# A change to a kernel

A Trainium2 kernel in raw Bass. Each change is traced through the code before it is run; then its result is given, and at the end why.

## The inputs

From the reference program:

~~~python
D_MODEL = 1024
BATCH = 1
SEQ = 256
DEPTH = 2
HEAD_DIM = 64
BRANCH_WIDTH = D_MODEL
N_BRANCH = 3
SSM_INNER = BRANCH_WIDTH
SSM_HEAD_DIM = 64
SSM_HEADS = SSM_INNER // SSM_HEAD_DIM
SSM_GROUPS = 4
SSM_HEADS_PER_GROUP = SSM_HEADS // SSM_GROUPS
SSM_STATE = 128
SSM_CONV_DIM = SSM_INNER + 2 * SSM_GROUPS * SSM_STATE
CONV_WIDTH = 4
SSD_CHUNK = 128
SWA_HEADS = BRANCH_WIDTH // HEAD_DIM
SWA_KV_HEADS = 4
SWA_GROUP = SWA_HEADS // SWA_KV_HEADS
SWA_WINDOW = 128
SWA_BLOCK = 128
FOX_HEADS = BRANCH_WIDTH // HEAD_DIM
FOX_BLOCK = 128
ROPE_THETA = 10000.0
NORM_EPS = 1e-6
IN_SIZES = (SSM_CONV_DIM, SSM_INNER, SSM_HEADS,
            SWA_HEADS * HEAD_DIM, SWA_KV_HEADS * HEAD_DIM, SWA_KV_HEADS * HEAD_DIM, BRANCH_WIDTH,
            FOX_HEADS * HEAD_DIM, FOX_HEADS * HEAD_DIM, FOX_HEADS * HEAD_DIM, FOX_HEADS, BRANCH_WIDTH,
            N_BRANCH * D_MODEL)
N_IN = sum(IN_SIZES)
DEPTH_2 = 1
MEM_LEN = 256
SSM_WIDTH = 512
SSM_GROUP = 16
SSM_STATE_2 = 64
def setup_inputs(seed=0):
    out = dict(first_inputs(seed))
    for name, value in second_inputs(seed + 1).items():
        if name != "x":
            out[name + "_2"] = value
    return out
def setup_inputs(seed=0):
    import zlib
    import numpy as np
    out = dict(_drawn_inputs(seed))
    spreads = {}
    factors = {'sinks': 3.731,
     'g_mem_2': 8.0,
     'lam_re_2': 64.0,
     'log_dt_2': 173.504,
     'c_im_2': 28.816,
     'g_q_2': 26.126,
     'g_k_2': 35.378,
     'g_qm_2': 6.594,
     'g_km_2': 7.961,
     'b_group_2': 52.976,
     'b_expert_2': 36.951,
     'lam_im_2': 8.0,
     'b_re_2': 8.0,
     'b_im_2': 8.0,
     'c_re_2': 8.0,
     'w_glu_2': 4.385,
     'g_ffn_2': 6.909}
    for name, (base, spread) in spreads.items():
        noise = np.random.default_rng([zlib.crc32(name.encode()), seed]).standard_normal(out[name].shape)
        drawn = base * np.exp(spread * noise) if base else spread * noise
        out[name] = __import__('jax').numpy.asarray(drawn.astype(out[name].dtype))
    for name, factor in factors.items():
        out[name] = (out[name] * factor).astype(out[name].dtype)
    return out
~~~

## The kernel

This version passes the check below. Parts that the changes do not touch are left out, as marked.

~~~python
from contextlib import ExitStack
from dataclasses import dataclass
import itertools
import numpy as np
import concourse.bass as bass
from concourse import mybir
F32 = mybir.dt.float32
F32R = mybir.dt.float32r
BF16 = mybir.dt.bfloat16
I32 = mybir.dt.int32
ALU = mybir.AluOpType
ACT = mybir.ActivationFunctionType
AX = mybir.AxisListType.X
ADD, SUB, MUL, MAX, MIN = ALU.add, ALU.subtract, ALU.mult, ALU.max, ALU.min
P = 128
D = 1024
S = 256
T = S // P
# ... lines 19 to 26 left out
PK = 2
CH = 512
# ... lines 29 to 43 left out
EXP, FF = 32, 512
NGRP, EPG = 4, 8
BLOCK_RANK = [0, 0, 1, 1, 2, 3, 4, 5, 6, 2] + list(range(7, EXP))
BLOCK_SKIP = [0, P, 0, P, 0, 0, 0, 0, 0, P] + [0] * (EXP - 7)
BLOCKS = len(BLOCK_RANK)
PAIRED = [min(S, 2 * S // (r + 1)) - skip <= P // 2 for r, skip in zip(BLOCK_RANK, BLOCK_SKIP)]
SLOTS = 2 * S
SLOT_QUARTERS = SLOTS // 256
LAST_START = [SLOTS - (P // 2 if paired else P) for paired in PAIRED]
UNITS_OF = 12
N_UNITS = UNITS_OF * BLOCKS
RING, LOOK = 8, 6
FIRST_FILLS = [0, 2, 1, 4, 3, 6, 5, 7]
SKIP = 1048576.0
# ... lines 58 to 69 left out
    for _ in range(head):
# ... lines 71 to 77 left out
    for _ in main:
        pass
def run(steps):
    for _ in steps:
# ... lines 82 to 85 left out
        for _ in range(pieces):
            next(main)
    for _ in main:
        pass
def idle(n):
    for _ in range(n):
# ... lines 92 to 97 left out
    def __call__(self, sem, by=1):
        self.n[sem.name] = self.n.get(sem.name, 0) + by
        return self.n[sem.name]
class Own:
    def __init__(self, engine, sem):
        self.engine, self.sem, self.n = engine, sem, {}
        self.last = None
    def did(self, inst, sem=None, value=None):
        sem = self.sem if sem is None else sem
        if value is None:
            value = self.n.get(sem.name, 0) + 1
        self.n[sem.name] = value
        inst.then_inc(sem, 1)
        self.last = (sem, value)
    def prev(self):
        sem, value = self.last
        self.engine.wait_ge(sem, value)
class Banks:
    def __init__(self, slots):
        self.slots, self.at = slots, 0
    def turn(self):
        self.at += 1
        return self.slots[(self.at - 1) % len(self.slots)]
# ... lines 121 to 152 left out
def build(nc, d, out):
    ctx = ExitStack()
    with ctx:
        starts = {}
        def sb(name, cols, dt=F32):
            starts[name] = -(-nc.sbuf_base // 32) * 32
            return ctx.enter_context(nc.sbuf_tensor(name, [P, cols], dt))
        def over_tile(name, cols, tile, skip=0, dt=F32R):
            return nc.alloc_sbuf_tensor_at(name, [P, cols], dt, offset=starts[tile] + 4 * skip)
        def sem(name):
            return ctx.enter_context(nc.semaphore(name))
        own_act, own_dve, own_pool = sem("act"), sem("dve"), sem("pool")
        in_ident, in_consts, in_cols, in_rows, in_mem, in_pos = (sem("in_" + n) for n in ("ident", "consts", "cols", "rows", "mem", "pos"))
        in_x = [sem(f"in_x{i}") for i in range(2)]
        in_rows2, in_final, in_glu, in_router, stored = (sem(n) for n in ("in_rows2", "in_final", "in_glu", "in_router", "stored"))
# ... lines 168 to 173 left out
        full = [sem(f"full{i}") for i in range(8)]
        drained = [sem(f"drained{i}") for i in range(8)]
# ... lines 176 to 186 left out
        turns_made, turned_abs, table_made = sem("turns_made"), sem("turned_abs"), sem("table_made")
        quarter_scaled, quarter_used, x_final = sem("quarter_scaled"), sem("quarter_used"), sem("x_final")
        in_moe = [sem(f"in_moe{i}") for i in range(6)]
        m_hi, m_lo, m_used = sem("m_hi_made"), sem("m_lo_made"), sem("m_used")
# ... lines 191 to 196 stand in the diff
        small_cols = sb("small_cols", d["cols"].shape[1])
        x_t = sb("x", T * D)
        h_hi, h_lo = sb("h_hi", KD * S, F32R), sb("h_lo", KD * S, F32R)
        y_hi, y_lo = sb("y_hi", KD * S, F32R), sb("y_lo", KD * S, F32R)
        merged = sb("merged", T * D)
        R = [sb(f"r{i}", T * D) for i in range(11)]
# ... lines 203 to 208 left out
        scratch = [sb(f"scratch{i}", CH) for i in range(4)]
# ... lines 210 to 214 left out
        bank_all = ctx.enter_context(nc.psum_tensor("bank", [P, 8 * CH], F32))
        banks = [bank_all[:, i * CH:(i + 1) * CH] for i in range(8)]
        ident, upto, ones_gt = consts[:, 0:128], consts[:, 128:256], consts[:, 256:512]
# ... lines 218 to 225 left out
        x3, m3 = tok(x_t[:, :]), tok(merged[:, :])
# ... lines 227 to 266 left out
        top1, top2, hot1, hot2, tot, key_1, key_2 = stat(T), stat(T), stat(T * EPG), stat(T * EPG), stat(T), stat(T), stat(T)
# ... lines 268 to 433 left out
        ht = [tok(over_tile(f"ht_{n}", T * D, f"r{2 + i}")[:, :]) for i, n in enumerate(("hi", "lo"))]
        xs = tuple(by_k(over_tile(f"xs_{n}", KD * SLOTS, f"r{4 + 2 * j}")[:, :], KD) for j, n in enumerate(("hi", "lo")))
# ... lines 436 to 443 left out
        hid = [R[1][:, i * FF:(i + 1) * FF] for i in range(2)]
        def apart(ap, k):
            return ap.rearrange("p (c k) -> p k c", k=k)
        hid_t = [(over_tile(f"hid_hi{i}", FF, "r1", D + i * FF), over_tile(f"hid_lo{i}", FF, "r0", i * FF)) for i in range(2)]
# ... lines 448 to 453 stand in the diff
        y_out = [merged[:, i * D:(i + 1) * D] for i in range(2)]
        slots = over_tile("slots", T * SLOTS, "scratch0")[:, :].rearrange("p (t s) -> p t s", t=T)
        router = by_k(R[1][:, 0:KD * (NGRP + EXP)], KD)
        gain_row = R[1][:, D:2 * D]
# ... lines 458 to 466 left out
        position = bias_rows[1][:, 240:244]
        start_f, before, beyond = (bias_rows[1][:, 248 + 36 * i:248 + 36 * i + BLOCKS] for i in range(3))
        key_col, rank_col, count_col, offset_col = (bias_rows[1][0:EXP, 460 + i:461 + i] for i in range(4))
        expert_i = bias_rows[1][:, 464:464 + BLOCKS].bitcast(I32)
        offset_all, count_all = (bias_rows[0][:, c:c + BLOCKS] for c in (304, 172))
        order_cols = scratch[2][0:EXP, 0:EXP + 3 * BLOCKS]
        ahead, ahead_count = scratch[2][0:EXP, 160:192], scratch[2][0:EXP, 192:224]
        position_i = bias_rows[1][:, 376:380].bitcast(I32)
# ... lines 475 to 477 left out
        counting = consts[:, CH:2 * CH]
# ... lines 479 to 481 left out
        def halves(n):
            hi, lo = w_halves[n % 4]
            _, cols, k = pieces[n]
            return tuple(a[:, 0:k * cols].rearrange("p (k n) -> p k n", k=k) for a in (hi, lo))
        def raw_of(n):
            c = (n % 6) * PK * CH
            _, cols, k = pieces[n]
            return w_raw[:, c:c + k * cols].rearrange("p (k n) -> p k n", k=k)
        acc, used_at, last_pv = {}, {}, {}
# ... lines 491 to 500 left out
        def tensor_program(e):
# ... lines 502 to 505 left out
            def take(ring, key):
                b = ring.turn()
                uses[b] += 1
                if uses[b] > 1:
                    e.wait_ge(drained[b], uses[b] - 1)
                acc[key] = (b, uses[b])
                return b, banks[b]
            def await_drained(key):
                b, n = acc[key]
                e.wait_ge(drained[b], n)
            def transposes(key, blocks, width=4, first=0):
                for g, b0 in enumerate(range(0, len(blocks), width), first):
# ... lines 518 to 520 left out
                    done.then_inc(full[b], 1)
# ... lines 522 to 562 left out
            def dense(chunks):
                for c in chunks:
# ... lines 565 to 569 left out
                    if c.out == "turned":
# ... lines 571 to 574 left out
                        done.then_inc(full[b], 1)
# ... lines 576 to 578 left out
                    if c.whole:
                        mine = []
                        for i in range(T * c.n_k // PK):
# ... lines 582 to 592 left out
                            if k0 + PK == c.n_k:
                                done.then_inc(full[b], 1)
# ... lines 595 to 608 left out
                    for k0 in range(0, c.n_k, c.pk):
# ... lines 610 to 614 left out
                        ends = k0 + PK == c.n_k
# ... lines 616 to 627 left out
            def attention(tag, units, heads, dv, keys_of, products, rest, v_of, p_buf, pT_buf):
                per_bank = min(CH // dv, heads)
                filled = {}
                for i in range(len(units) + 2):
                    if i < len(units):
# ... lines 633 to 635 left out
                        last = [products(h0 + j, t, got[j][1][:, 0:keys], not rest) for j in range(2)]
                        for added in rest:
                            last = [added(h0 + j, t, got[j][1][:, 0:keys]) for j in range(2)]
# ... lines 639 to 808 left out
            def sparse():
# ... lines 810 to 814 left out
                for t in range(T):
                    for par in range(2):
# ... lines 817 to 820 left out
                        done.then_inc(full[b], 1)
# ... lines 822 to 841 left out
            def ssm():
# ... lines 843 to 845 left out
                def inputs(u):
                    k, j2 = divmod(u, 2)
                    e.wait_ge(in_b[k % 2], 32 * (k // 2 + 1))
                    for w in range(2):
# ... lines 850 to 852 left out
                        done.then_inc(full[b], 1)
                def outputs(k):
# ... lines 855 to 861 left out
                    done.then_inc(full[b], 1)
# ... lines 863 to 875 left out
                for k in range(0, 4, 2):
# ... lines 877 to 880 left out
                    done.then_inc(full[b], 1)
# ... lines 882 to 886 left out
            def route_quarter(q):
# ... lines 888 to 894 left out
                if q == 3:
                    done.then_inc(full[b], 1)
# ... lines 897 to 907 left out
            def moe():
                gate_up, down, turned, chosen_banks, misc = Banks([0, 1]), Banks([2, 3]), Banks([4]), Banks([5, 6]), Banks([7])
# ... lines 910 to 921 left out
                e.matmul(bank[0:EXP, 3 * EXP:3 * EXP + 1], m1, ones_bf[:, 0:1], start=False, stop=True).then_inc(full[b], 1)
                e.wait_ge(order_in, 4)
                b, bank = take(turned, ("order",))
                e.matmul(bank[:, 0:EXP + 3 * BLOCKS], ones[0:EXP, :], order_cols, start=True, stop=True).then_inc(full[b], 1)
                def select(q, f, ring=chosen_banks):
# ... lines 927 to 932 left out
                    done.then_inc(full[b], 1)
                def turn_hidden(x):
                    await_drained(("up", x))
                    b, bank = take(turned, ("gate_t" if PAIRED[x] else "hid", x))
                    if PAIRED[x]:
                        await_drained(("gate", x))
                        for j, rows_of in enumerate((gate_rows[x % 2], up_rows[x % 2])):
                            if j:
                                done.then_inc(full[b], 1)
                                b, bank = take(chosen_banks, ("up_t", x))
                            for k in range(4):
                                done = e.transpose(bank[:, k * P:(k + 1) * P], rows_of[:, k * P:(k + 1) * P], ident)
                    else:
                        for k in range(4):
                            done = e.transpose(bank[:, k * P:(k + 1) * P], hid[x % 2][:, k * P:(k + 1) * P], ident)
                    done.then_inc(full[b], 1)
                e.wait_ge(slots_ready, 1)
                e.wait_ge(ht_hi_made, 2 * T)
                early = Banks([5, 6, 2, 3, 4, 0, 1])
                for n, f in enumerate(FIRST_FILLS):
                    if n == 2:
                        e.wait_ge(ht_lo_made, 2 * T)
                    select(0, f, early)
                for x in range(BLOCKS + 1):
                    for i in range(units_in(x)):
# ... lines 958 to 963 stand in the diff
                            for f in range(2 * i, 2 * i + 2):
                                await_drained(("xs", 0, f))
                        if 0 < x < BLOCKS and i == 0:
                            e.wait_ge(window_hi, x)
                            e.wait_ge(window_lo, x)
                        if i == units_in(x) - 4 and x:
                            await_drained(("up_t" if PAIRED[x - 1] else "hid", x - 1))
                            got = [take(down, ("down", x - 1, n)) for n in range(2)]
                        if whole_unit(u):
# ... lines 973 to 975 left out
                            for n, (b, bank) in enumerate(got):
                                done = e.matmul(bank[0:P // 2, :], hid_whole[(x - 1) % 2][:, k * P // 2:(k + 1) * P // 2],
                                                raw[:, n * CH:(n + 1) * CH], start=k == 0, stop=k == 3)
                        else:
                            e.wait_ge(m_lo, halved_before[u] + 1)
                            hi, lo = unit_halves(halved_before[u])
                            if x < BLOCKS and i < 8:
                                for j in range(2):
                                    k, cols = 2 * (i % 4) + j, slice(j * FF, (j + 1) * FF)
                                    if PAIRED[x]:
                                        both_halves = windows[x % 2][0][:, k, :]
                                        e.matmul(bank_up[:, :], both_halves, hi[:, cols], start=k == 0, stop=False)
                                        done = e.matmul(bank_up[:, :], both_halves, lo[:, cols], start=False, stop=k == KD - 1)
                                    else:
                                        done = product(bank_up[:, :], tuple(a[:, k, :] for a in stationary(x)), (hi[:, cols], lo[:, cols]), k == 0, k == KD - 1)
                            else:
                                k = i % 4
                                for n, (b, bank) in enumerate(got):
# ... lines 994 to 1000 left out
                                                   (hi[:, n * CH:(n + 1) * CH], lo[:, n * CH:(n + 1) * CH]), k == 0, k == 3)
                        done.then_inc(m_used, 1)
                        if i in fill_steps(x):
                            f = 2 * x + fill_steps(x).index(i)
# ... lines 1005 to 1010 stand in the diff
                e.wait_ge(masks_made, 1)
                weave(dense(L[l]["mamba"]), mamba(l), n_pieces(L[l]["mamba"]), MAMBA)
                weave(dense(L[l]["window"]), window(l), n_pieces(L[l]["window"]), WINDOW)
                weave(dense(L[l]["forget"]), forget(l), n_pieces(L[l]["forget"]), FORGET)
                if l < LAYERS - 1:
                    weave(dense(L[l]["last"]), next_norm(l + 1), n_pieces(L[l]["last"]), NEXT)
                else:
                    weave(dense(L[l]["last"]), prepare(), n_pieces(L[l]["last"]), PREPARE)
# ... lines 1019 to 1025 left out
            weave(dense(e2["last"]), bridge(), n_pieces(e2["last"]), BRIDGE)
            moe()
        @block.vector
        def vector_program(v):
# ... lines 1030 to 1032 left out
            def await_full(key):
                b, n = acc[key]
                v.wait_ge(full[b], n)
                return b, n, banks[b]
            def await_drained(key):
                b, n = acc[key]
                v.wait_ge(drained[b], n)
            def tt(out_, a, b, op, sem=None, value=None):
                o.did(v.tensor_tensor(out_, a, b, op), sem, value)
            def ts(out_, a, s1, s2, op0, op1=None, sem=None, value=None):
                o.did(v.tensor_scalar(out_, a, s1, s2, op0) if op1 is None else v.tensor_scalar(out_, a, s1, s2, op0, op1), sem, value)
            def stt(out_, a, s1, b, op0, op1, sem=None, value=None):
                o.did(v.scalar_tensor_tensor(out_, a, s1, b, op0, op1), sem, value)
# ... lines 1046 to 1069 left out
            def split_half(s, half):
                for j in range(T):
# ... lines 1072 to 1075 left out
                    tt(by_k(scratch[2 + j][:, :], 4), by_k(bank[:, :], 4), bc(small_cols[:, s.col0 + 4 * half:s.col0 + 4 * half + 4], P), MUL, drained[b], n)
# ... lines 1077 to 1092 left out
            def do_split(s):
# ... lines 1094 to 1100 left out
                if s.col0 is None:
                    for g, (hi, lo), k in groups:
                        b, n, bank = await_full(("split", s.tag, g))
                        v.wait_ge(half_made, nx(half_made))
                        tt(lo, by_k(bank[:, 0:w * P], w), hi.bitcast(F32), SUB, drained[b], n)
                    return
                for g in range(len(groups) + 1):
                    if g < len(groups):
# ... lines 1109 to 1112 left out
                        tt(by_k(scratch[2 + g % 2][:, 0:w * P], w), by_k(bank[:, 0:w * P], w), bc(small_cols[:, s.col0 + k:s.col0 + k + w], P), MUL, drained[b], n)
# ... lines 1114 to 1117 left out
            def evict(c, tiles):
                for t in tiles if c.out != "turned" else ():
                    if c.out == "silu":
# ... lines 1121 to 1124 left out
                        stt(c.dst(t), e_t[:, 0:c.n], 1.0, bank[:, 0:c.n], ADD, MUL, drained[b], n)
                    elif c.out == "branch" and c.whole:
# ... lines 1127 to 1129 left out
                        if c.first:
                            stt(c.dst(t), g, 1.0, bank[:, :], ADD, MUL, drained[b], n)
                        else:
                            stt(g, g, 1.0, bank[:, :], ADD, MUL, drained[b], n)
                            o.prev()
                            tt(c.dst(t), c.dst(t), g, ADD, merged_ready)
                    elif c.out == "branch":
                        await_drained(((c.name[0], "gate", c.name[2]), t))
                        b, n, bank = await_full((c.name, t))
                        if c.first:
                            stt(c.dst(t), scratch[2 + t][:, :], 1.0, bank[:, :], ADD, MUL, drained[b], n)
                        else:
                            stt(scratch[2 + t][:, :], scratch[2 + t][:, :], 1.0, bank[:, :], ADD, MUL, drained[b], n)
                            o.prev()
                            tt(c.dst(t), c.dst(t), scratch[2 + t][:, :], ADD, merged_ready)
                    elif c.out == "residual":
# ... lines 1146 to 1148 left out
                        else:
                            stt(c.dst(t), bank[:, :], 0.5, c.dst(t), MUL, ADD, drained[b], n)
# ... lines 1151 to 1459 left out
            def table(half):
# ... lines 1461 to 1470 left out
                for i in range(2):
                    cols = slice(i * D, (i + 1) * D)
# ... lines 1473 to 1574 left out
            def ssm():
# ... lines 1576 to 1613 left out
                def skip(k):
                    b, n, bank = await_full(("ys", k))
                    dcol = small_cols[:, COLS2["d_skip"] + k:COLS2["d_skip"] + k + 1]
                    stt(ysT[:, k, :], uT[:, k, :], dcol, bank[:, 0:S], MUL, ADD, drained[b], n)
# ... lines 1618 to 1659 left out
            def gain_quarter(q):
                half, t = QUARTERS[q]
                await_drained((("out2", half), t))
                cols = slice(half * CH, (half + 1) * CH)
# ... lines 1664 to 1677 left out
            def route():
# ... lines 1679 to 1686 left out
                for t in range(T):
                    stt(lg3[:, t, :], lv[:, t, 0:NGRP], r[:, t:t + 1], b_grp, MUL, ADD)
                    stt(le3[:, t, :], lv[:, t, NGRP:NGRP + EXP], r[:, t:t + 1], b_exp, MUL, ADD, *((drained[b], n) if t == T - 1 else ()))
# ... lines 1690 to 1730 left out
                ts(order_cols[:, 0:EXP], ident[0:EXP, 0:EXP], offset_col, None, MUL, sem=order_in)
# ... lines 1732 to 1737 left out
                tt(tok(place), tok(bank[:, 0:T * EXP]), offset.unsqueeze(1).to_broadcast([P, T, EXP]), ADD, drained[b], n)
                tt(count_all, by_rank[:, EXP + BLOCKS:EXP + 2 * BLOCKS], block_skip, SUB)
                tt(offset_all, by_rank[:, EXP + 2 * BLOCKS:EXP + 3 * BLOCKS], block_skip, ADD, drained[bo], no)
# ... lines 1741 to 1747 left out
            def slots_of(q):
                cols = slice(q * 256, (q + 1) * 256)
                for t in range(T):
                    ts(slots[:, t, cols], counting[:, cols], position[:, t:t + 1], None, ALU.is_equal)
                o.prev()
                for t in range(T):
                    stt(slots[:, t, cols], counting[:, cols], position[:, T + t:T + t + 1], slots[:, t, cols].bitcast(F32), ALU.is_equal, ADD,
                        slots_ready if t == T - 1 else None)
            def starts():
                tt(start_f, offset_all, block_last, MIN)
                o.prev()
                o.did(v.tensor_copy(start_i, start_f), starts_ready)
                tt(before, offset_all, start_f, SUB)
                o.prev()
                tt(beyond, before, count_all, ADD)
                o.prev()
                ts(before, before, lane, SKIP, ALU.is_gt, MUL)
                ts(beyond, beyond, lane, SKIP, ALU.is_le, MUL)
                o.prev()
# ... lines 1767 to 1773 stand in the diff
                v.wait_ge(ht_hi_made, q + 1)
                stt(dst[1], src, row_r[:, t:t + 1], dst[0].bitcast(F32), MUL, SUB, ht_lo_made)
            def weights():
                tt(tok(lg), tok(lg), bc(g_gate, NGRP), SUB, soft_in)
                tt(top2, top2, top1, SUB, soft_in)
# ... lines 1779 to 1781 left out
                ts(tot, top2, 1.0, None, ADD)
# ... lines 1783 to 1785 left out
                o.did(v.reciprocal(top1, tot))
                o.prev()
                tt(top2, top2, top1, MUL)
# ... lines 1789 to 1794 left out
            def move_window(x):
# ... lines 1796 to 1800 left out
                if x >= 2:
                    v.wait_ge(m_used, first_unit(x - 2) + 8)
                v.tensor_copy(window_parts(x)[1], xs[1][:, :, bass.DynSlice(start, SLOTS - LAST_START[x])]).then_inc(window_lo, 1)
            def moe():
# ... lines 1805 to 1822 left out
                for x in range(BLOCKS + 1):
                    for i in range(units_in(x)):
                        u = first_unit(x) + i
                        y = x if i == 8 else 0 if (x, i) == (1, 0) else None
                        if y is not None and y < BLOCKS:
# ... lines 1828 to 1830 left out
                            v.wait_ge(m_used, first_unit(y) + 8)
                            if PAIRED[y]:
                                o.did(v.tensor_copy(by_k(up_rows[y % 2], 4), apart(banks[bu][:, :], 4)), drained[bu], nu)
                            else:
                                tt(by_k(hid[y % 2], 4), apart(banks[bu][:, :], 4), by_k(hid[y % 2], 4), MUL, drained[bu], nu)
                        if x and i == (3 if x < BLOCKS else 0):
# ... lines 1837 to 1851 left out
                            else:
                                tt(lo[:, :], bank[:, :], hi[:, :].bitcast(F32), SUB, drained[b], n)
                        for n in halves_due(u):
                            low_half(n)
                        if halves_of and (i == 5 or x == BLOCKS):
                            at, whole, part = halves_of.pop()
                            v.wait_ge(hid_product, sum(PAIRED[:at]))
                            tt(part[1], whole[:, P:2 * P], part[0].bitcast(F32), SUB, hid_halves)
                        if late and late[0][0] <= u:
                            fill(*late.pop(0)[1])
                        if i in fill_steps(x):
                            f = 2 * x + fill_steps(x).index(i)
                            if f % 2:
                                late.append((u + 1, (1, f)))
                        if i == (8 if x else 4) and x + 1 < BLOCKS:
# ... lines 1867 to 1882 stand in the diff
                    split_half(L[l]["h"], 0)
                yield
                split_half(L[l]["h"], 1)
                row_factor()
                yield
                if l == 0:
# ... lines 1889 to 1893 left out
                    o.did(v.tensor_copy(idbf[:, :], ident), masks_made)
                    v.wait_ge(gates_hi, 1)
                    tt(gates_half[1], gates_raw, gates_half[0].bitcast(F32), SUB, gates_lo)
# ... lines 1897 to 1926 left out
        def scalar_program(a):
# ... lines 1928 to 1931 left out
            def await_full(key):
                b, n = acc[key]
                a.wait_ge(full[b], n)
                return b, banks[b]
            def await_drained(key):
                b, n = acc[key]
                a.wait_ge(drained[b], n)
            def feed(upto):
                while n_fed[0] <= min(upto, n_halved - 1):
# ... lines 1941 to 1945 left out
                    a.copy(halves(n)[0], raw_of(n)).then_inc(w_hi, 1)
# ... lines 1947 to 1961 left out
            def split_half(s, half):
                for j in range(T):
                    await_drained(("split", s.tag, 2 * half + j))
                    a.copy(s.pair[0][:, 4 * half:4 * half + 4, j * P:(j + 1) * P], by_k(scratch[2 + j][:, :], 4)).then_inc(half_made, 1)
            def do_split(s):
                w = width_of(s)
                if s.whole:
                    for g, (dst,), k in groups_of(s) if s.col0 is None else ():
                        b, bank = await_full(("split", s.tag, g))
                        if s.scale is None:
                            a.copy(dst, by_k(bank[:, 0:w * P], w)).then_inc(drained[b], 1)
# ... lines 1973 to 1975 left out
                for g, (hi, lo), k in groups_of(s):
                    if s.col0 is None:
                        b, bank = await_full(("split", s.tag, g))
                        a.copy(hi, by_k(bank[:, 0:w * P], w)).then_inc(half_made, 1)
                    else:
                        await_drained(("split", s.tag, g))
                        a.copy(hi, by_k(scratch[2 + g % 2][:, 0:w * P], w)).then_inc(half_made, 1)
            def evict(c, tiles):
                if c.out == "turned":
# ... lines 1985 to 1987 left out
                    a.copy(c.dst, bank[0:c.n, 0:S]).then_inc(drained[b], 1)
                    return
                for t in tiles:
                    if c.out == "plain":
                        b, bank = await_full((c.name, t))
                        if c.whole:
                            a.copy(c.dst(t), bank[:, 0:c.n]).then_inc(drained[b], 1)
# ... lines 1995 to 1997 left out
                    elif c.out == "silu":
# ... lines 1999 to 2001 left out
                        a.activation(scratch[len(silus) % 2][:, 0:c.n], bank[:, 0:c.n], ACT.Tanh, scale=row_h[:, t:t + 1]).then_inc(tanh_made, 1)
# ... lines 2003 to 2006 left out
                    elif c.out == "gate":
# ... lines 2008 to 2012 left out
                        a.activation(scratch[2 + t][:, :], bank[:, :], ACT.Tanh, scale=row_h[:, t:t + 1]).then_inc(drained[b], 1)
# ... lines 2014 to 2036 left out
            def copy_out(key, dst):
                b, bank = await_full(key)
                a.copy(dst, bank).then_inc(drained[b], 1)
            def copy_blocks(key, yT_, n_k):
                w = min(4, n_k)
                for g in range(T * n_k // w):
                    t, k = divmod(g * w, n_k)
                    b, bank = await_full(key + (g,))
                    a.copy(yT_[:, k:k + w, t * P:(t + 1) * P], by_k(bank[:, 0:w * P], w)).then_inc(drained[b], 1)
# ... lines 2046 to 2120 left out
            def window(l):
                b, bank = await_full(("inv", l, 0))
                a.copy(inverse, bank[0:3, 0:S]).then_inc(drained[b], 1)
# ... lines 2124 to 2196 left out
            def fill(q, f):
                b, bank = await_full(("xs", q, f))
                a.copy(xs[0][:, f:f + 2, q * 256:(q + 1) * 256], by_k(bank[:, :], 2)).then_inc(drained[b], 1)
            def move_window(x):
# ... lines 2201 to 2205 left out
                if x >= 2:
                    a.wait_ge(m_used, first_unit(x - 2) + 8)
                a.copy(window_parts(x)[0], xs[0][:, :, bass.DynSlice(start, SLOTS - LAST_START[x])]).then_inc(window_hi, 1)
            def high_half(n):
                u = halved_units[n]
                a.wait_ge(in_moe[load_of(u)[0]], 16 * (load_of(u)[1] + 1))
                if n >= RING:
                    a.wait_ge(m_used, halved_units[n - RING] + 1)
                elif n == 0:
                    await_full(("router",))
                a.copy(unit_halves(n)[0], unit_raw(u)).then_inc(m_hi, 1)
            def copy_quarter(q):
                half, t = QUARTERS[q]
                b, bank = await_full(("split", "ffn", q))
                a.copy(h_all[:, 4 * half:4 * half + 4, t * P:(t + 1) * P], by_k(bank[:, :], 4)).then_inc(drained[b], 1)
# ... lines 2221 to 2239 left out
            def moe():
# ... lines 2241 to 2251 left out
                for x in range(BLOCKS + 1):
                    for i in range(units_in(x)):
                        u = first_unit(x) + i
                        if i == 0 and x >= 2:
                            a.wait_ge(m_used, u)
                            if x >= 4:
                                a.wait_ge(scattered[x % 2], 16 * (x // 2 - 1))
                            for n in range(2):
                                b, _ = acc[("down", x - 2, n)]
                                rows_of = P // 2 if PAIRED[x - 2] else P
                                a.copy(y_out[x % 2][0:rows_of, n * CH:(n + 1) * CH], banks[b][0:rows_of, :]).then_inc(drained[b], 1)
                        if x and i == (3 if x < BLOCKS else 0):
# ... lines 2264 to 2266 left out
                            else:
                                b, bank = await_full(("hid", x - 1))
                                a.copy(hid_t[(x - 1) % 2][0][:, :], bank[:, :]).then_inc(hid_hi_made, 1)
                        for n in halves_due(u):
                            high_half(n)
                        if x and PAIRED[x - 1] and i == (4 if x < BLOCKS else 0):
                            a.wait_ge(hid_done, sum(PAIRED[:x]))
                            a.copy(hid_part[(x - 1) % 2][0], hid_whole[(x - 1) % 2][:, P:2 * P]).then_inc(hid_product, 1)
# ... lines 2275 to 2282 left out
                        if x < BLOCKS and i == 5:
                            b, n = acc[("gate", x)]
                            a.wait_ge(m_used, first_unit(x) + 4)
                            if PAIRED[x]:
                                a.copy(by_k(gate_rows[x % 2], 4), apart(banks[b][:, :], 4)).then_inc(drained[b], 1)
                            else:
                                a.activation(by_k(hid[x % 2], 4), apart(banks[b][:, :], 4), ACT.Silu).then_inc(drained[b], 1)
# ... lines 2290 to 2299 stand in the diff
                    a.wait_ge(in_x[0], 16 * T)
                yield
                split_half(L[l]["h"], 1)
                if l == 0:
                    squares(x3, normed, 0)
# ... lines 2305 to 2308 left out
                squares(x3, normed, 1).then_inc(squares_summed, 1)
                a.wait_ge(factor_made, l + 1)
                yield
                if l == 0:
                    a.wait_ge(in_gates, 16 * LAYERS)
                    a.copy(gates_half[0], gates_raw).then_inc(gates_hi, 1)
# ... lines 2315 to 2344 left out
        def pool_program(g):
# ... lines 2346 to 2367 left out
            def scale_quarter(k):
# ... lines 2369 to 2378 left out
                g.tensor_tensor(c0, c0, tmc[1], SUB)
# ... lines 2380 to 2383 left out
            def braided():
                g.wait_ge(bias_used, sum(c.bias is not None for e in L for c in e["forget"] + e["last"]))
                for k in range(4):
                    scale_quarter(k)
            def store_rows(x):
                if x == 0:
                    g.wait_ge(rows_ready, 1)
                for key in (("down", x, 0), ("down", x, 1)):
                    b, n = acc[key]
                    g.wait_ge(drained[b], n)
                n = P // 2 if PAIRED[x] else P
                g.indirect_dma_start(d["y_rows"][:, :], bass.IndirectOffsetOnAxis(ap=row_i[0:n, x:x + 1], axis=0), y_out[x % 2][0:n, :], None,
# ... lines 2396 to 2409 stand in the diff
            o.prev()
            norm_root()
            store_gates()
            for l in range(LAYERS):
                per = len([c for c in L[l]["forget"] + L[l]["last"] if c.bias is not None])
# ... lines 2415 to 2419 left out
            for _ in range(3):
# ... lines 2421 to 2424 left out
        def sync_program(s):
# ... lines 2426 to 2441 left out
            def load_rows(l):
# ... lines 2443 to 2446 left out
                s.dma_start(rows[:, 0:80], d["rows"][:, r0:r0 + 80].to_broadcast([P, 80])).then_inc(in_rows, 16)
            def prepare():
# ... lines 2449 to 2454 left out
                s.dma_start(pos_i[:, T:T + S], d["pos"].to_broadcast([P, S])).then_inc(in_pos, 16)
# ... lines 2456 to 2464 left out
            def ssm():
                yield
                for u in range(8):
                    if u in (1, 3):
                        for w in range(2):
                            b, n = acc[("bu", u // 2, 1, w)]
                            s.wait_ge(full[b], n)
                        load_b(u // 2 + 2)
                    if u in (3, 5):
                        b, n = acc[("ys", (u - 3) // 2)]
                        s.wait_ge(full[b], n)
# ... lines 2476 to 2482 left out
            def load_x(half):
                for t in range(T):
                    s.dma_start(x3[:, t, half * CH:(half + 1) * CH], d["x"][t * P:(t + 1) * P, half * CH:(half + 1) * CH]).then_inc(in_x[half], 16)
            load_x(0)
            s.dma_start(ident, d["consts"][:, 0:P]).then_inc(in_ident, 16)
            feed(0)
            s.dma_start(small_cols[:, :], d["cols"]).then_inc(in_cols, 16)
# ... lines 2490 to 2504 left out
            s.dma_start(rows2[:, :], d["rows"][:, r0:r0 + n_small].to_broadcast([P, n_small])).then_inc(in_rows2, 16)
            b, n = acc[("memT", 3)]
            s.wait_ge(full[b], n)
            s.dma_start(R[9][:, 0:D], d["rows"][:, ROWS2["final"]:ROWS2["final"] + D].to_broadcast([P, D])).then_inc(in_final, 16)
# ... lines 2509 to 2515 left out
            def load_half(expert, x, kind, j):
                slot = 2 * ("w_gate", "w_up", "w_down").index(kind) + j
                if x:
                    u = first_unit(x - 1) + 2 * slot if slot < 4 else first_unit(x) + 8 + 2 * j
                    s.wait_ge(*((m_used, u + 2) if whole_unit(u) else (m_lo, halved_before[u + 2])))
# ... lines 2521 to 2525 left out
            def bridge():
# ... lines 2527 to 2531 left out
                s.dma_start(gain_row, d["rows"][:, ROWS2["ffn"]:ROWS2["ffn"] + D].to_broadcast([P, D])).then_inc(in_gain, 16)
                s.wait_ge(y_ssm_done, 1)
                s.dma_start(counting, d["consts"][:, 1280:1280 + CH]).then_inc(in_counting, 16)
                s.dma_start(bias_rows[0][:, 0:3 * BLOCKS], d["consts"][:, 1280 + CH:1280 + CH + 3 * BLOCKS]).then_inc(in_blocks, 16)
                b, n = acc[("split", ("mem", 2), 1)]
                s.wait_ge(full[b], n)
                yield from idle(len(BRIDGE))
            weave(dense(e2["last"]), bridge(), n_pieces(e2["last"]), BRIDGE)
# ... lines 2540 to 2544 left out
            for x in range(BLOCKS + 2):
                if x < BLOCKS:
                    experts.append(s.value_load(expert_i[0:1, x:x + 1], min_val=0, max_val=EXP - 1))
                    load_half(experts[x], x, "w_gate", 0)
                    load_half(experts[x], x, "w_gate", 1)
                for j in range(2):
                    load_down(x - 2, j, True)
                    if x < BLOCKS:
# ... lines 2553 to 2562 stand in the diff
    c[:, 0:128] = np.eye(P)
    c[:, 128:256] = i[:, None] <= i[None, :]
    c[:, 256:384] = 1.0
    c[:, 384:512] = i[:, None] > i[None, :]
    c[:, 512:640] = np.where(i[:, None] >= i[None, :], 0.0, NEG)
# ... lines 2568 to 2586 left out
def kernel(**inputs):
# ... lines 2588 to 2592 left out
    cols, at = [], []
# ... lines 2594 to 2646 left out
    d["y_rows"] = nc.dram_tensor("y_rows", (2 * S, D), F32, kind="Internal").ap()
# ... lines 2648 to 2651 left out
~~~

## The check

Each version is built for the chip and then run in the instruction-level simulator with its race detector on. The run must end, and the outputs must be finite and agree with the reference within bounds. A version can fail by a data race, a semaphore race, a deadlock, NaN or inf, wrong values, a read of memory that it has not written, or a refusal by the build. The simulator fills memory that was never written with NaN and refuses most reads of bytes that still belong to an earlier tile. The race detector takes semaphore waits and drains, with what follows from them, as order. Queue order serves between TensorE's matmuls and transposes, except in the row-tile case below; on another engine it does not order a compute instruction's write after an earlier compute instruction's read, whatever the distance. It also counts as data races, when nothing orders them, two engines on one PSUM bank and 32-partition quadrant, reads included; two matmuls from different row tiles of one tiling mode into one bank and quadrant; and two Pool instructions in which different Q7 cores both read or both write the same 16 partitions, the cores being counted from each operand's start partition. A wait on an engine's compute instruction covers its earlier compute instructions. Most reads of SBUF or PSUM bytes last written under another tensor's name are refused, padding included.

## Change 1, to the kernel above

~~~diff
--- before.py
+++ after.py
@@ -191,6 +191,7 @@
         in_gain, ht_hi_made, ht_lo_made, mask_ready, slots_ready = (sem(n) for n in ("in_gain", "ht_hi_made", "ht_lo_made", "mask_ready", "slots_ready"))
         router_ready, gained_made, token_factor, in_counting = (sem(n) for n in ("router_ready", "gained_made", "token_factor", "in_counting"))
         order_in, order_ready, in_blocks, hid_hi_made, hid_product, hid_halves, hid_done = (sem(n) for n in ("order_in", "order_ready", "in_blocks", "hid_hi_made", "hid_product", "hid_halves", "hid_done"))
+        last_in = sem("last_in")
         starts_ready, rows_ready, own_rows_ready, window_hi, window_lo = (sem(n) for n in ("starts_ready", "rows_ready", "own_rows_ready", "window_hi_made", "window_lo_made"))
         scattered, in_y = ([sem(f"{n}{i}") for i in range(2)] for n in ("scattered", "in_y"))
         consts = sb("consts", 1280)
@@ -448,6 +449,12 @@
         gate_rows, up_rows = hid, [over_tile(f"up_rows{i}", FF, "r1", D + i * FF, F32)[:, :] for i in range(2)]
         gate_t, hid_whole = ([over_tile(f"{n}{i}", FF // 2, "r0", i * FF + j * FF // 2, F32)[:, :] for i in range(2)] for j, n in enumerate(("gate_t", "hid_whole")))
         gate_silu_t = [h[:, 0:FF // 2] for h in hid]
+        last_blocks = (BLOCKS - 2, BLOCKS - 1)
+        last_by_token = scratch[1][:, 0:2 * P].rearrange("p (w t s) -> p w t s", w=2, t=T)
+        of_last = scratch[1][:, 2 * P:3 * P].rearrange("p (t s) -> p t s", t=T)
+        last_mask = scratch[1][:, 3 * P:4 * P].rearrange("p (w s) -> p w s", w=2)
+        last_weights = scratch[0][0:P // 2, :].rearrange("p (w t s) -> p w t s", w=2, t=T)
+        own_rows = [[R[3][:, 0:D], R[3][:, D:2 * D]], [R[2][:, D:2 * D], R[0][:, D:2 * D]]]
         def two_sums(bank):
             return bank.rearrange("p (k h s) -> p k s h", k=4, h=2)
         hid_part = [tuple(over_tile(f"hid_part_{n}{i}", P, "r1", D + i * FF + j * P)[:, :] for j, n in enumerate(("hi", "lo"))) for i in range(2)]
@@ -958,6 +965,22 @@
                         u = first_unit(x) + i
                         if x and i == (2 if x < BLOCKS else 0):
                             turn_hidden(x - 1)
+                        if (x, i) == (3, 0):
+                            e.wait_ge(last_in, 1)
+                            b, bank = take(misc, ("last",))
+                            for w in range(2):
+                                for t in range(T):
+                                    c = (2 * w + t) * P
+                                    done_last = e.transpose(bank[0:P // 2, c:c + P], last_by_token[:, w, t, :], ident)
+                            done_last.then_inc(full[b], 1)
+                        if x == BLOCKS and i == 0:
+                            await_drained(("last",))
+                            ends = Banks([0, 1, 7, 5])
+                            for n in range(2):
+                                await_drained(("down", last_blocks[0], n))
+                                for t in range(T):
+                                    _, bank_end = take(ends, ("end", t, n))
+                                    e.matmul(bank_end[:, :], last_weights[:, 0, t, :], y_out[last_blocks[0] % 2][0:P // 2, n * CH:(n + 1) * CH], start=True, stop=False)
                         if x < BLOCKS and i in (0, 4):
                             b_up, bank_up = take(gate_up, (("gate", "up")[i // 4], x))
                         if x == 0 and i < 4:
@@ -1005,6 +1028,12 @@
                             if f == 0:
                                 e.wait_ge(slots_ready, 2)
                             select(1, f)
+                for n in range(2):
+                    await_drained(("down", last_blocks[1], n))
+                    for t in range(T):
+                        b = acc[("end", t, n)][0]
+                        e.matmul(banks[b][:, :], last_weights[:, 1, t, :], y_out[last_blocks[1] % 2][0:P // 2, n * CH:(n + 1) * CH],
+                                 start=False, stop=True).then_inc(full[b], 1)
             for l in range(LAYERS):
                 weave(dense(L[l]["first"]), first(l), n_pieces(L[l]["first"]), FIRST, 0)
                 e.wait_ge(in_consts, 16)
@@ -1767,7 +1796,22 @@
                 stt(before, start_f, lane, before, ADD, ADD)
                 o.prev()
                 tt(row_i, before, beyond, ADD, rows_ready)
-                ts(position_i, position, -1.0, None, ADD, sem=own_rows_ready)
+                ts(start_f[:, 0:4], position, offset_all[:, last_blocks[0]:last_blocks[0] + 1], SKIP, ALU.is_gt, MUL)
+                o.prev()
+                stt(position_i, position, -1.0, start_f[:, 0:4], ADD, ADD, own_rows_ready)
+            def last_rows():
+                places = counting[:, LAST_START[-1]:SLOTS]
+                for w, x in enumerate(last_blocks):
+                    ts(last_mask[:, w, :], places, offset_all[:, x:x + 1], None, ALU.is_gt)
+                o.prev()
+                tt(last_mask[:, 0, :], last_mask[:, 0, :], last_mask[:, 1, :], SUB)
+                for t in range(T):
+                    ts(of_last[:, t, :], places, position[:, t:t + 1], top1[:, t:t + 1], ALU.is_equal, MUL)
+                    ts(last_by_token[:, 1, t, :], places, position[:, T + t:T + t + 1], top2[:, t:t + 1], ALU.is_equal, MUL)
+                o.prev()
+                tt(of_last, of_last, last_by_token[:, 1, :, :], ADD)
+                o.prev()
+                tt(last_by_token, of_last.unsqueeze(1).to_broadcast([P, 2, T, P // 2]), last_mask.unsqueeze(2).to_broadcast([P, 2, T, P // 2]), MUL, last_in)
             def low_quarter(q):
                 half, t = QUARTERS[q]
                 dst, src = quarter_of(q)
@@ -1867,16 +1911,23 @@
                             move_window(x + 1)
                         if (x, i) == (1, 5):
                             next(weighing)
-                b, n = acc[("down", BLOCKS - 1, 1)]
-                v.wait_ge(m_used, N_UNITS)
-                v.wait_ge(scattered[(BLOCKS - 1) % 2], 16 * ((BLOCKS - 1) // 2))
-                o.did(v.tensor_copy(y_out[(BLOCKS - 1) % 2][0:P // 2, CH:D], banks[b][0:P // 2, :]), drained[b], n)
+                        if (x, i) == (2, 5):
+                            o.prev()
+                            last_rows()
+                        if (x, i) == (3, 5):
+                            b, n, bank = await_full(("last",))
+                            o.did(v.tensor_copy(last_weights.rearrange("p w t s -> p (w t s)"), bank[0:P // 2, :]), drained[b], n)
                 for t in range(T):
                     v.wait_ge(in_y[t], 32)
-                    yt = R[2 + t][:, :].rearrange("p (c d) -> p c d", c=2)
-                    stt(x3[:, t, :], yt[:, 0, :], top1[:, t:t + 1], x3[:, t, :], MUL, ADD)
-                    o.prev()
-                    stt(x3[:, t, :], yt[:, 1, :], top2[:, t:t + 1], x3[:, t, :], MUL, ADD, x_final)
+                    stt(x3[:, t, :], own_rows[t][0], top1[:, t:t + 1], x3[:, t, :], MUL, ADD)
+                    o.prev()
+                    stt(x3[:, t, :], own_rows[t][1], top2[:, t:t + 1], x3[:, t, :], MUL, ADD)
+                o.prev()
+                for n in range(2):
+                    for t in range(T):
+                        b, _, bank = await_full(("end", t, n))
+                        cols = slice(n * CH, (n + 1) * CH)
+                        tt(x3[:, t, cols], x3[:, t, cols], bank[:, :], ADD, x_final)
             def first(l):
                 if l == 0:
                     v.wait_ge(in_cols, 16)
@@ -2290,10 +2341,11 @@
                         if (x, i) == (1, 3):
                             softmax(lg)
                             softmax(top2)
-                b, n = acc[("down", BLOCKS - 1, 0)]
                 a.wait_ge(m_used, N_UNITS)
                 a.wait_ge(scattered[(BLOCKS - 1) % 2], 16 * ((BLOCKS - 1) // 2))
-                a.copy(y_out[(BLOCKS - 1) % 2][0:P // 2, 0:CH], banks[b][0:P // 2, :]).then_inc(drained[b], 1)
+                for n in range(2):
+                    b, _ = acc[("down", BLOCKS - 1, n)]
+                    a.copy(y_out[(BLOCKS - 1) % 2][0:P // 2, n * CH:(n + 1) * CH], banks[b][0:P // 2, :]).then_inc(drained[b], 1)
             def first(l):
                 if l == 0:
                     split_half(L[l]["h"], 0)
@@ -2396,14 +2448,17 @@
                                      bounds_check=2 * S - 1, oob_is_err=False).then_inc(scattered[x % 2], 16)
             def moe():
                 norm_root()
-                for x in range(BLOCKS):
+                for x in range(last_blocks[0]):
                     store_rows(x)
+                    if 14 <= x < 18:
+                        o.did(g.memset(own_rows[(x - 14) // 2][x % 2], 0.0))
+                o.prev()
                 g.wait_ge(own_rows_ready, 1)
                 for i in range(2):
-                    g.wait_ge(scattered[i], 16 * ((BLOCKS + 1 - i) // 2))
+                    g.wait_ge(scattered[i], 16 * ((last_blocks[0] + 1 - i) // 2))
                 for t in range(T):
                     for c in range(2):
-                        g.indirect_dma_start(R[2 + t][:, c * D:(c + 1) * D], None, d["y_rows"][:, :],
+                        g.indirect_dma_start(own_rows[t][c], None, d["y_rows"][:, :],
                                              bass.IndirectOffsetOnAxis(ap=position_i[:, c * T + t:c * T + t + 1], axis=0),
                                              bounds_check=SLOTS - 1, oob_is_err=False).then_inc(in_y[t], 16)
             o.did(g.memset(minus_half, -0.5))
@@ -2553,10 +2608,11 @@
                         load_half(experts[x], x, "w_up", j)
                 for j in range(2):
                     load_down(x - 1, j, False)
-            for t in range(T):
-                s.wait_ge(x_final, t + 1)
-                s.dma_start(out[t * P:(t + 1) * P, :], x3[:, t, :]).then_inc(stored, 16)
-            s.wait_ge(stored, 16 * T)
+            for n in range(2):
+                for t in range(T):
+                    s.wait_ge(x_final, n * T + t + 1)
+                    s.dma_start(out[t * P:(t + 1) * P, n * CH:(n + 1) * CH], x3[:, t, n * CH:(n + 1) * CH]).then_inc(stored, 16)
+            s.wait_ge(stored, 32 * T)
 def shape_constants():
     i = np.arange(P)
     c = np.zeros((P, 1280 + CH + 3 * BLOCKS), np.float32)
~~~

### Trace

1. The diff, hunk by hunk.
- New semaphore `last_in`.
- New views: `last_by_token`, `of_last`, `last_mask` in scratch1; `last_weights` in scratch0, partitions 0:64; `own_rows` in R[3], R[2] second half, R[0] second half.
- Tensor: four transposes into bank 7 at (3,0); at x=35, first-half matmuls into banks 0, 1, 7, 5.
- Tensor tail: closing matmuls for block 34.
- Vector: `position_i` gains a SKIP term; new `last_rows`.
- Vector loop and tail: calls at (2,5) and (3,5); the block 34 copy removed; new final adds.
- Scalar tail: both halves of block 34 copied.
- Pool: stores 33 blocks, four memsets, gathers into `own_rows`.
- Sync: four half-row stores.

2. Numbers. `BLOCKS` = 10 + 25 = 35, so `last_blocks` = (33, 34), with ranks 30 and 31. The constant `N_UNITS` = 420 fits 8 units for x=0, 12 for each of x=1..34 and 4 for x=35 (8 + 408 + 4), so `first_unit(35)` = 416. Both last blocks are paired: 512//31 = 16 rows at most. Hence offset_33 ≥ 512 − 32 = 480 and `start_f = min(offset, 448)` = 448 for both. One window of 64 places serves both, as `places = counting[:, LAST_START[-1]:SLOTS]` assumes.

3. Is the mask right by one? `slots` compares `counting` with `position`, and the old row index is `position - 1`, so places are 1-based. `places > offset` means row ≥ offset, agreeing with `before > lane` in `starts`. The subtraction of mask 1 leaves offset_33 < place ≤ offset_34. An expert with zero rows gives an empty mask. Values are right.

4. `position_i`: the term `position > offset_33` times 1048576 pushes exactly the rows of blocks 33 and 34 beyond `bounds_check=SLOTS - 1`. Could `start_f[:, 0:4]` still have a reader? Its last reader is `stt(before, start_f, lane, before, ...)`, followed by `o.prev()`, before `row_i` and the new write. A second `o.prev()` stands before `position_i`. `own_rows_ready` goes up once, and Pool waits for 1.

5. `slots` spans 1024 columns from scratch0, therefore scratch0 and scratch1 both. Can `last_rows` at (2,5) overwrite slots that TensorE still reads? Window 2 can start at row 256, so quarter 1 has to be filled before `move_window(2)`, which Vector issues at (1,8). Those fills follow `select(1, f)`, in TensorE order. `fill_steps` is left out, but its use `f = 2 * x + index` together with that need puts all eight fills at x ≤ 1. Vector itself takes the odd fills, f=7 included, after the full bank. The overwrite therefore follows the reads, to the extent the printed lines show.

6. Inside `last_rows`: the masks are written, `o.prev()`, the in-place subtraction, two `ts` per t into disjoint parts, `o.prev()`, the sum, `o.prev()`, the product. The product overwrites `last_by_token[:, 1]`, whose reader was the sum, now waited for. Sizes are 2·2·64 = 256, 2·64 = 128 and 2·64 = 128, filling 512 columns. Every byte is written under the scratch1 name before it is read. Two pointer scalars in one `ts` are both fp32, so they share a dtype, as the Trainium skill's page on VectorE asks. Operands of the product have three free dimensions. The weights are advanced at (1,5), and `o.prev()` at (2,5) covers what Vector issued up to there; the end of `weights` is left out.

7. At (3,0) TensorE waits `last_in` ≥ 1, which Vector raises at (2,5) with no need of block 3. `take(misc, ...)` on bank 7 waits for its earlier drain. The transposes map [128, 64] to [64, 128], 4·128 = 512 columns, one bank. Vector copies at (3,5) after `await_full`, raising `drained`. The copy writes scratch0 rows 0:64, all 512 columns, and TensorE reads them after `await_drained(("last",))`. No cycle appears.

8. At x=35, `turn_hidden(34)` comes first and waits for the gate and up drains. Then `await_drained(("down", 33, n))`: Scalar at (35,0) waits `m_used` ≥ 416, units TensorE has already issued, and `scattered[1]` ≥ 16·(17−1) = 256. Odd blocks 1..31 are sixteen scatters, 256. It writes y_out[35 % 2 = 1], and the matmul reads y_out[33 % 2 = 1]. They match.

9. The `ends` banks: 0 and 1 are drained gate and up; 7 is drained "last"; 5 last held `up_t` of block 33, and `take` waits for its drain. Can that drain depend on something TensorE has not yet issued? Its transposes precede, and TensorE has already awaited that drain at (34,8), by `await_drained` on `up_t` of block 33, so it comes. The remaining units write banks 2 and 3, so no new start clears the open groups: the PSUM page puts the clearing at one bank and its quadrants, and these groups each own a bank.

10. Tail. Scalar waits `m_used` ≥ 420, raised by unit 419, before TensorE's tail waits. `scattered[0]` ≥ 16·17 = 272: even blocks 0..32 are 17 scatters, 272. It copies banks 2 and 3 into y_out[0] and raises each `drained`, which TensorE awaits for (34, n). The removed Vector copy leaves its `drained` increment to Scalar, so the count is kept. `full` goes up once per `ends` use, on the stop matmul. Operands are fp32 on both sides, K=64, M=128, N=512. Rows outside the mask are finite products of filled slots and meet weight zero.

11. Pool. Memsets at x = 14, 15, 16, 17 give [0][0], [0][1], [1][0], [1][1], all four, from partition 0. ht_hi and ht_lo lie in r2 and r3, and their last select is far ahead of the drain of block 14 that `store_rows(14)` waits for. `hid_lo`, `gate_t` and `hid_whole` end at column 1024 of r0, so R[0][:, 1024:2048] is clear of them. Whether left-out lines put another moe tile into these halves cannot be seen. `o.prev()` orders the last memset, and with it the earlier ones, before the gathers. Waits are 16·17 and 16·16, equal to the 33 scatters. Skipped rows remain zero, not old `ht` bytes.

12. Vector tail: `in_y[t]` ≥ 32 fits two gathers. The second `stt` waits on the first, and `o.prev()` precedes the adds. Each add has one PSUM operand after `full`. `x_final` climbs 1..4 in order n·2+t+1; Sync stores disjoint halves while later halves are written, and 4·16 = 64 = `32 * T`.

13. Weighing: no fault was found. The riskiest accesses are the reuse of scratch0 and scratch1 over `slots`, closed by the fills Vector awaits before (2,5), and the early memsets of `own_rows`, closed by the `drained` wait in `store_rows` for the tiles printed. Hidden tiles in r0 and r2 are the remaining doubt, and would show as a race or wrong values. The forecast is a pass.

Verdict before the run: it passes the check (chance of passing: 79 in 100).

### Result

The version deadlocked.

~~~text
DeadlockException: Deadlock detected!
simulate(): machine quiescent with 9 timeline(s) still parked — deadlock:
  Core 0: DVE is stuck at I-14617 (TensorTensor, kernel.py:1070): full0 (Sem136) is 55 and must be >= 90. Everything found on this core that adds to it has run; PE I-9749 (Matmult, kernel.py:1035) is the last in program order.
  Core 0: PL is stuck at I-20810 (EventSemaphore, just after kernel.py:2461): barrier_Pool_Activation_PE_DVE_SP_gather (Sem96) is 2 and must be >= 4. SP I-20807 (Drain, just after kernel.py:2614) would add 1, but comes 5 instructions after I-20788, where SP is stuck; 1 more instruction would add to it.
  Core 0: SP is stuck at I-20788 (DMACopy, kernel.py:2614): x_final (Sem209) is 0 and must be >= 1. DVE I-14617 (TensorTensor, kernel.py:1070) would add 1, but DVE is stuck at it; 3 more instructions would add to it.
  Core 0: PE is stuck at I-20804 (EventSemaphore, just after kernel.py:1035): barrier_Pool_Activation_PE_DVE_SP_release (Sem97) is 0 and must be >= 1. PL I-20811 (EventSemaphore) would add 4, but comes 1 instruction after I-20810, where PL is stuck.
  Core 0: ACT is stuck at I-20802 (EventSemaphore, just after kernel.py:2348): barrier_Pool_Activation_PE_DVE_SP_release (Sem97) is 0 and must be >= 1. PL I-208
~~~

## Trying a fix

DVE is stuck in the final adds: `full0` is 55, it needs 90, and everything that adds to it has run. `await_full` compares `full[b]` with `uses[b]`, which `take` raises at every use. The `gate_up` ring puts `gate` in bank 0 and `up` in bank 1 for each of 35 blocks, and those units raise `m_used`, never `full`: 90 - 35 = 55. The added `await_full(("end", t, n))` set this off; bank 1 has the same shortfall. SP and the barriers follow from it; the ACT line is cut. A repair needs a completion count that matches. Raising `full` in all units would touch much more. `m_used` ends at `N_UNITS` and only TensorE raises it, so the four closing matmuls can continue it, for all four banks.

~~~diff
--- before.py
+++ after.py
@@ -1034,5 +1034,5 @@
                         b = acc[("end", t, n)][0]
                         e.matmul(banks[b][:, :], last_weights[:, 1, t, :], y_out[last_blocks[1] % 2][0:P // 2, n * CH:(n + 1) * CH],
-                                 start=False, stop=True).then_inc(full[b], 1)
+                                 start=False, stop=True).then_inc(m_used, 1)
             for l in range(LAYERS):
                 weave(dense(L[l]["first"]), first(l), n_pieces(L[l]["first"]), FIRST, 0)
@@ -1926,5 +1926,6 @@
                 for n in range(2):
                     for t in range(T):
-                        b, _, bank = await_full(("end", t, n))
+                        bank = banks[acc[("end", t, n)][0]]
+                        v.wait_ge(m_used, N_UNITS + n * T + t + 1)
                         cols = slice(n * CH, (n + 1) * CH)
                         tt(x3[:, t, cols], x3[:, t, cols], bank[:, :], ADD, x_final)
~~~

The closing matmuls raise `m_used` from 420 to 421..424 in the order n, t, and Vector waits for the same values in the same order. Earlier waits stay safe, because the new increments come from TensorE after those they count. No later `full` wait depends on the four banks. The remaining risk is a fault in the final adds or half-row stores, which the deadlock hid, or wrong values from masks or left-out tiles; this weighs moderately. Chance of passing: 87 in 100.

The patched version passed the check.

The run confirms that Vector's final adds are reached and that all four closing sums arrive with right values (simulator only, not run on a chip). The patch cures the fault: each wait now counts the increments of the closing matmuls themselves, in the order n, t. It gives up no overlap and no part of the change. Bank 1's shortfall was counted from the code, and no run tested it alone.

## Why change 1 failed

The deciding rule comes from the code: a wait on `full[b]` at the count that `take` recorded in `acc[key]` can be met only if every earlier use of the bank raised `full[b]`. Before the change the gate, up and down results were read after waits on `m_used`, and the old tail waited for `N_UNITS`. A chip would hang too, since the program holds no further increment; the Trainium skill's page on debugging hangs lists unsatisfiable semaphore waits.

The trace in hindsight. Step 10 went wrong: "`full` goes up once per `ends` use". That is true, but the awaited value is the total of uses of the bank, and the earlier uses were not counted. Step 12 repeats the gap with "Each add has one PSUM operand after `full`", and step 13's "no fault was found" rests on it.

Step 9 noted that banks 0 and 1 had served gate and up, and checked only their drains. The printed lines show the shortfall: `take(gate_up, ...)` raises `uses`, the unit loop ends in `done.then_inc(m_used, 1)`, and both readers wait on `m_used` (`first_unit(x) + 4` on Scalar, `first_unit(y) + 8` on Vector), with no `await_full` among the lines printed there (three of Vector's are left out).

The unit, scatter and `x_final` counts in steps 2, 8, 10, 11 and 12 recount correctly. The patched version keeps them, and lets `m_used` run four past `N_UNITS`.

To carry over. When a change puts a new result in a reused PSUM bank and waits on a per-bank counter at the bank's use count, check that every earlier use of that bank raised that counter; uses signalled through another semaphore leave the wait out of reach.
